# A change to a kernel

A Trainium2 kernel in raw Bass. Each change is traced through the code before it is run; then its result is given, and at the end why.

## The inputs

From the reference program:

~~~python
D_MODEL = 1024
BATCH = 1
SEQ = 512
DEPTH = 1
D_CONV = D_MODEL // 2
CONV_WIDTH = 31
M_INNER = D_MODEL // 2
M_HEADS = 4
M_HEAD_DIM = M_INNER // M_HEADS
QK_CONV_WIDTH = 4
CHUNK = 64
N_GROUPS = 4
E_PER_GROUP = 8
N_EXPERTS = N_GROUPS * E_PER_GROUP
TOP_K = 2
D_EXPERT = D_MODEL // 2
EXPERT_ROWS = 128
RMS_EPS = 1e-6
LN_EPS = 1e-5
IN_WIDTHS = (D_CONV, D_CONV, M_INNER, M_INNER, M_INNER, M_INNER, M_HEADS, M_HEADS, D_MODEL, D_MODEL)
D_IN = 2 * D_CONV + 4 * M_INNER + 2 * M_HEADS + 2 * D_MODEL
DEPTH_2 = 2
N_A_LAYERS = DEPTH_2 // 2
N_B_LAYERS = DEPTH_2 - N_A_LAYERS
A_HEADS = 8
A_DK = 128
A_DV = 128
A_CONV = 4
A_CHUNK = 64
A_QK = A_HEADS * A_DK
A_V = A_HEADS * A_DV
A_IN = 2 * A_QK + 2 * A_V + 2 * A_HEADS
B_HEADS = 16
B_KV_HEADS = 4
B_GROUP = B_HEADS // B_KV_HEADS
B_DH = 64
B_WINDOW = 128
B_BLOCK = 128
FFN_DIM = 2816
FFN_CONV = 3
EPS = 1e-6
_drawn_inputs = setup_inputs
def setup_inputs(seed=0):
    out = dict(first_inputs(seed))
    for name, value in second_inputs(seed + 1).items():
        if name != "x":
            out[name + "_2"] = value
    return out
def setup_inputs(seed=0):
    import zlib
    import numpy as np
    out = dict(_drawn_inputs(seed))
    spreads = {}
    factors = {'g_norm1': 6.671,
     'conv_dw_b': 5.256,
     'conv_ln_g': 8.0,
     'conv_ln_b': 6.669,
     'qk_conv_b': 7.338,
     'm_norm_g': 8.0,
     'g_norm2': 3.239,
     'b_rg': 8.0,
     'b_re': 8.0,
     'kv_norm_2': 3.631,
     'kv_b_2': 3.668,
     'b_norm_2': 6.147,
     'b_b_q_2': 8.0,
     'b_b_o_2': 9.834,
     'f_conv_b_2': 2.992,
     'b_sinks_2': 7.7}
    for name, (base, spread) in spreads.items():
        noise = np.random.default_rng([zlib.crc32(name.encode()), seed]).standard_normal(out[name].shape)
        drawn = base * np.exp(spread * noise) if base else spread * noise
        out[name] = __import__('jax').numpy.asarray(drawn.astype(out[name].dtype))
    for name, factor in factors.items():
        out[name] = (out[name] * factor).astype(out[name].dtype)
    return out
~~~

## The kernel

This version passes the check below. Parts that the changes do not touch are left out, as marked.

~~~python
from contextlib import ExitStack
import numpy as np
import concourse.bass as bass
from concourse import mybir
ALU = mybir.AluOpType
ACT = mybir.ActivationFunctionType
AX = mybir.AxisListType.X
F32 = mybir.dt.float32
F32R = mybir.dt.float32r
I32 = mybir.dt.int32
P = 128
D = 1024
# ... lines 13 to 55 left out
CONSTS = [("ident", P), ("ones", P), ("after", P), ("tri_strict", P), ("tri_incl", P),
# ... lines 57 to 105 left out
def build(nc, xt_in, wada, wall, wexp, w_if, w_router, w_ab, vecs, rows, b_if, cst_in, ints, att_bias, out_t):
# ... lines 107 to 110 left out
    with ctx:
        def sb(name, shape, dt=F32):
            return ctx.enter_context(nc.sbuf_tensor(name, shape, dt))
# ... lines 114 to 118 left out
        PS = ctx.enter_context(nc.psum_tensor("PS", [P, 8, 512], F32))
# ... lines 120 to 154 left out
        ident, ones = C("ident"), C("ones")
# ... lines 156 to 164 left out
        both = sb("both", [P, NG + E])
# ... lines 166 to 185 left out
        rs = [carve(NT) for _ in range(14)]
        r4 = [carve(NT, NG) for _ in range(3)]
        r8 = [carve(NT, EPG) for _ in range(5)]
        asg = [carve(NT, E) for _ in range(6)]
        onehot = [carve(NT, PAIR_ROWS) for _ in range(FIXED)]
        key = [carve(NT, 2) for _ in range(FIXED)]
# ... lines 192 to 194 left out
        er = [carve(E) for _ in range(10)]
# ... lines 196 to 199 left out
        posi = sb("posi", [P, 2, NT], I32)
# ... lines 201 to 327 left out
        def _(sp):
# ... lines 329 to 406 left out
                downs(before)
                rwait(sp, S("m_pc"), done + m_done(-1, 1))
                gates(1, second)
                rwait(sp, S("m_pc"), done + m_done(-1, 3))
                up_second(first[1])
                rwait(sp, S("m_pc"), done + m_done(-1, 5))
                downs(first)
                up_first(1, second[0])
            with sp.Fori(AHEAD, n) as d:
                done = 2 * PRODUCTS * d
                before, first, second = experts(2 * d - 1), experts(2 * d), experts(2 * d + 1)
                rwait(sp, S("m_pc"), done + m_done(-2, 3))
                up_second(before[1])
                rwait(sp, S("m_pc"), done + m_done(-2, 5))
                downs(before)
                gates(0, first)
                up_first(0, first[0])
                rwait(sp, S("m_pc"), done + m_done(-1, 3))
                up_second(first[1])
                rwait(sp, S("m_pc"), done + m_done(-1, 5))
                downs(first)
                gates(1, second)
                up_first(1, second[0])
            last = experts(2 * m + 1)
            rwait(sp, S("m_pc"), 2 * PRODUCTS * m + m_done(0, 3))
            up_second(last[1])
            rwait(sp, S("m_pc"), 2 * PRODUCTS * m + m_done(0, 5))
            downs(last)
            rwait(sp, S("m_sg"), 8 * n)
            for q in range(2):
                rwait(sp, S(f"xg{q}"), rows_in_at(None, n))
            sp.dma_start(wab[:], w_ab).then_inc(S("small2"), 16)
            for u in range(NU1, NU1 + 2):
                sp.dma_start(ring[:, u % 2], wall[u]).then_inc(S(f"unit{u % 2}"), 16)
            rwait(sp, S("sc0"), 32 * n + 16 * NT)
            sp.wait_ge(S("sc1"), 16 * (RESTS + NT))
            rwait(sp, S("m_pc"), 2 * PRODUCTS * n)
            for t in range(NT):
                sp.dma_start(A[:, 4 * t:4 * t + 4, :], y_asg.rearrange("(t p c) d -> t p (c d)", p=P, c=2)[t]).then_inc(S(f"to_A{t}"), 16)
            def load(u):
                if UNITS[u] in ("a_in7", "a_out0"):
                    sp.wait_ge(S("mm"), UNIT_USED[UNITS[u - 1]])
                    slot = 0
                else:
                    sp.wait_ge(S("mm"), UNIT_USED[UNITS[u - 2]])
                    slot = u % 2
                sp.dma_start(ring[:, slot], wall[u]).then_inc(S(f"unit{u % 2}"), 16)
            def load_up(layer):
                u0 = UIDX[f"up{layer}_0"]
                load(u0)
                load(u0 + 1)
                with sp.Fori(0, (FU - 3) // 2) as i:
                    for j in range(2):
                        sp.wait_ge(S("mm"), 8 * i + UNIT_USED[UNITS[u0 + j]])
                        sp.dma_start(ring[:, (u0 + j) % 2], wall[bass.ds(2 * i + u0 + 2 + j, 1)].rearrange("a p k n -> p (a k) n")).then_inc(S(f"unit{(u0 + j) % 2}"), 16)
                load(u0 + FU - 1)
            for u in range(NU1 + 2, UIDX["up0_0"]):
                if u == UIDX["a_out1"]:
                    sp.wait_ge(S("d_sm"), 2 * (NT - 1))
                load(u)
            load_up(0)
            for u in range(UIDX["down0_0"], UIDX["w_q1"] + 1):
                load(u)
            sp.wait_ge(S("xt"), 40)
            sp.dma_start(A[:, 12:20, :], att_bias.rearrange("p a b -> p (a b)").rearrange("p (a b) -> p a b", b=512)).then_inc(S("bias"), 16)
            for u in range(UIDX["w_q1"] + 1, UIDX["up1_0"]):
                load(u)
            load_up(1)
            for u in range(UIDX["down1_0"], NU):
                load(u)
            for q in range(NT):
                sp.wait_ge(S("h"), KD + q + 1)
                sp.dma_start(out_t[q], out_rows[:, q]).then_inc(S("out"), 16)
            sp.wait_ge(S("out"), 16 * NT)
# ... lines 481 to 486 stand in the diff
                freed(pe, g - 2)
                w = ring[:, unit_slot(name)]
                for j in range(4):
                    for k in range(k_tiles):
                        last = mm(PS[:, 4 * (g % 2) + j, :], w[:, k0 + k, j * P:(j + 1) * P], rhs(k), start=k == 0, stop=k == k_tiles - 1)
                    last.then_inc(S("mm"), 1)
            def wait_h(n):
                pe.wait_ge(S("h"), KD * (n + 1))
            def norm(n, bank):
                for k in range(KD):
                    pe.wait_ge(S("sq"), sq_count(n) + k + 1)
                    mm(PS[:, bank, :], ones, sq[:, k % 2, :], start=k == 0, stop=k == KD - 1).then_inc(S("sq_used"), 1)
            def norm_quarters(n):
                for k in range(KD):
                    g = QUARTER * (k % 4)
                    pe.wait_ge(S("sq"), sq_count(n) + k + 1)
                    last = mm(PS[g:g + QUARTER, NORM_BANK[n], :], ones[:, 0:QUARTER], A[:, k, :], start=k < 4, stop=k >= 4)
                last.then_inc(S("sq_used"), 1)
            def norm_total(n):
                pe.wait_ge(S("sq"), sq_count(n + 1))
                mm(PS[:, NORM_BANK[n], :], ones, sq[:, 0, :], start=True, stop=True).then_inc(S("sq_used"), 1)
            pe.wait_ge(S("small"), 32)
            norm(0, 0)
            def ada_rows(a):
                pe.wait_ge(S(ada_sem(a)), 16 * (1 if a < 4 else a // 2))
                w = ada_place(a)
                if 2 <= a < 6:
                    pe.wait_ge(S("ada_ev"), a - 1)
                for k in range(KD):
                    g = QUARTER * (k % 4)
                    last = mm(PS[g:g + QUARTER, ada_bank(a), :], sil_rows[:, k, :], w[:, k, :], start=k < 4, stop=k >= 4)
                last.then_inc(S("ada_row"), 1)
            def ada_cols(a, bank):
                if a < 6:
                    pe.wait_ge(S("ada_ev"), a + 1)
                else:
                    pe.wait_ge(S("ada_used"), a - 5)
                for j in range(4):
                    last = mm(PS[:, bank, 4 * a + j:4 * a + j + 1], ada_sums(a)[:, j * P:(j + 1) * P], ones[:, 0:1], start=True, stop=True)
                last.then_inc(S("ada_sum"), 1)
# ... lines 527 to 533 stand in the diff
                return mm(out, w[1], x_[0], start=False, stop=last_)
            def wait_split(n):
                pe.wait_ge(S("h_lo"), KD * (n + 1 + (MIX_SETS if n else 0)))
            for k in range(KD):
                pe.wait_ge(S("h_lo"), k + 1)
                last = product(PS[0:64, 4, :], (wif_hi[:, k, :], wif_lo[:, k, :]), (x_r[:, k, :], h_r[:, k, :]), k == 0, k == KD - 1)
            last.then_inc(S("if_mm"), 1)
            ada_rows(4)
            def v_rows():
                pe.wait_ge(S("ev_act"), 36)
                for t in range(NT):
                    for hd in range(MH):
                        last = nc.tensor.transpose(PS[:, t, hd * P:(hd + 1) * P], A[:, 16 + hd, t * P:(t + 1) * P], ident)
                last.then_inc(S("gT_mm"), 1)
            def conv_mean():
                pe.wait_ge(S("ev_act"), 38)
                pe.wait_ge(S("cv"), CT)
                for i in range(CT):
                    last = mm(PS[:, 0, :], ones, A[:, 40 + i, :], start=i == 0, stop=i == CT - 1)
                last.then_inc(S("cl_mm"), 1)
            def conv_var():
                for i in range(CT):
                    pe.wait_ge(S("cl_sq"), i + 1)
                    last = mm(PS[:, 3, :], ones, A[:, 4 + i, :], start=i == 0, stop=i == CT - 1)
                last.then_inc(S("cl_mm"), 1)
            def gate_columns():
                pe.wait_ge(S("g_rows"), 1)
                for t in range(NT):
                    last = nc.tensor.transpose(PS[:, 2, 256 + 4 * t:260 + 4 * t], gr[5][:, t * P:(t + 1) * P], ident[0:4, 0:4])
                last.then_inc(S("gT_mm"), 1)
            for g in range(10):
                if g == 1:
                    pe.wait_ge(S("if_ev"), 2)
                freed(pe, g - 2)
                for j in range(4):
                    p = 4 * g + j
                    if (g, j) in MOD_AT:
                        pe.wait_ge(S("mod_ev"), 2 + MOD_AT.index((g, j)))
                    pe.wait_ge(S("w_lo"), p + 1)
                    for k in range(KD):
                        last = product(PS[:, 4 * (g % 2) + j, :], (in_hi(p)[:, k, :], ring_r[:, g % 2, k, j * P:(j + 1) * P]),
                                       (x_r[:, k, :], h_r[:, k, :]), k == 0, k == KD - 1)
                    last.then_inc(S("mm"), 1)
                    if j < 2 and g in (0, 2, 4, 8):
                        n = (0, 2, 4, 8).index(g)
                        ada_cols(4 + 2 * n + j, MOD_BANK[n])
                    if p == 0:
                        ada_rows(5)
                    if p == 36:
                        v_rows()
                    if p == 37:
                        conv_mean()
                        gate_columns()
                    if p == 38:
                        conv_var()
            pe.wait_ge(S("g_rows"), 2)
            pe.wait_ge(S("em"), 3)
            pe.wait_ge(S("gT_ev"), 1)
            def head_maxima(hd):
                mm(PS[:, 4, :], max_of[:, hd * P:(hd + 1) * P], max_rows, start=True, stop=True).then_inc(S("ml_s"), 1)
            def head_scores(hd):
                pe.wait_ge(S("qk"), 2 * hd + 2)
                for s in range(NT):
                    mm(score_place(s), A[:, 48 + hd, s * P:(s + 1) * P], A[:, 44 + hd, s * P:T], start=True, stop=True).then_inc(S("ml_s"), 1)
            pe.wait_ge(S("ev_act"), 39)
            head_maxima(0)
            head_scores(0)
            pe.wait_ge(S("ev_act"), 41)
            for hd in range(MH):
                if hd == 1:
                    pe.wait_ge(S("cl_ev"), 1)
                if hd >= 2:
                    pe.wait_ge(S("ml_ad"), hd - 1)
                for s in range(NT):
                    pe.wait_ge(S("ml_p"), NT * hd + s + 1)
# ... lines 609 to 621 left out
                    mm(PS[:, 4 + hd, :], inverse_of[:, hd * P:(hd + 1) * P], inverse_hi, start=True, stop=False)
                    mm(PS[:, 4 + hd, :], inverse_of[:, hd * P:(hd + 1) * P], inverse_lo, start=False, stop=True).then_inc(S("ml_n"), 1)
            def head_means():
                for hd in range(MH):
                    pe.wait_ge(S("ml_h"), 1 + hd + 1)
                    mm(PS[:, 4 + hd, :], ones, A[:, 8 + hd, :], start=True, stop=True).then_inc(S("ml_mu"), 1)
            def head_vars():
                for hd in range(MH):
                    pe.wait_ge(S("ml_sq"), hd + 1)
                    mm(PS[:, 4 + hd, :], ones, A[:, 12 + hd, :], start=True, stop=True).then_inc(S("ml_var"), 1)
            def out_tile_of(q, u_hi, u_lo):
                slot, ks, cols = out_piece(q)
                pe.wait_ge(S("w_lo"), PIECES_IN + q + 1)
                w_lo = ring_r[:, slot, ks, cols]
                for k in range(CT):
                    last = product(PS[:, mix_bank(q), :], (out_hi(q)[:, k, :], w_lo[:, k, :]), (u_hi(k), u_lo(k)), k == 0, k == CT - 1)
                last.then_inc(S("mm"), 1)
            pe.wait_ge(S("h_lo"), KD + CT)
            for q in range(8):
                if q == 2:
                    inverse_rows()
                    head_means()
                if q == 3:
                    head_vars()
                if q >= 4:
                    pe.wait_ge(S("ev_dve"), q - 3)
                out_tile_of(q, lambda k: h_r[:, k, :], lambda k: h_hi_r[:, 2 + k, :])
            pe.wait_ge(S("ml_std"), MH)
            pe.wait_ge(S("h_lo"), 2 * KD)
            for q in range(8, 16):
                if q >= 12:
                    pe.wait_ge(S("ev_dve"), q - 7)
                out_tile_of(q, lambda k: hid_r[:, 16 + k, :], lambda k: hid_r[:, 8 + k, :])
            def router_logits(ks):
                for k in ks:
                    pe.wait_ge(S("xt"), k + 1)
                    last = mm(PS[HALF * (k % 2):HALF * (k % 2 + 1), 4, :], wg[:, k, :], x[:, k, :], start=k < 2, stop=k >= KD - 2)
                return last
            def square_sums(ks):
                for k in ks:
                    g = QUARTER * (k % 4)
                    pe.wait_ge(S("sq"), sq_count(1) + k + 1)
                    last = mm(PS[g:g + QUARTER, 5, :], ones[:, 0:QUARTER], x2[k], start=k < 4, stop=k >= 4)
                return last
            for p in range(KD):
                if p == KD - 1:
                    pe.wait_ge(S("wg"), 5)
                    pe.wait_ge(S("xt"), KD - 2)
                    mm(PS[:, 7, 0:NG + E], ones, wshift[:, 0, 0:NG + E], start=True, stop=True).then_inc(S("logits"), 1)
                    router_logits(range(KD - 2))
                    square_sums(range(4))
                pe.wait_ge(S("ev_dve"), p + 9)
                pe.wait_ge(S("w_lo"), PIECES_IN + 16 + p + 1)
                for k in range(KD):
                    if p == 0:
                        pe.wait_ge(S("h_lo"), 2 * KD + k + 1)
                    last = product(PS[:, mix_bank(16 + p), :], (in_hi(p)[:, k, :], ring_r[:, unit_slot(f"w_out{p // 4}"), k, (p % 4) * P:(p % 4 + 1) * P]),
                                   (merged_hi(k), a_r(24 + k)[:, 0, :]), k == 0, k == KD - 1)
                last.then_inc(S("mm"), 1)
            router_logits(range(KD - 2, KD)).then_inc(S("logits"), 1)
            square_sums(range(4, KD)).then_inc(S("logits"), 1)
            pe.wait_ge(S("eps"), 8)
            pe.wait_ge(S("rexp"), 1)
            for t in range(NT):
                last = mm(PS[:, 6, 64 * t:64 * t + NG + E], lgT[:, t * P:(t + 1) * P], both[:], start=True, stop=True)
            last.then_inc(S("logits"), 1)
            pe.wait_ge(S("rg"), 1)
            for t in range(NT):
                last = mm(PS[:, 7, 64 + t:65 + t], sums_q[:, t * P:(t + 1) * P], ones[:, 0:1], start=True, stop=True)
            last.then_inc(S("logits"), 1)
            def tokens_T(t):
                if t >= 2:
                    pe.wait_ge(S("ht_ev"), t - 1)
                for k in range(KD):
                    last = nc.tensor.transpose(PS[:, 2 * (t % 2) + k // 4, (k % 4) * P:(k % 4 + 1) * P], x[:, k, t * P:(t + 1) * P], ident)
# ... lines 697 to 706 stand in the diff
                    for lo, n, e, bank in ((0, HALF, 0, 5), (HALF, HALF, 1, 5), (P, QUARTER, 0, 4)):
                        v = 4 * (NT * f + t) + 2 * e
                        last = mm(PS[lo % P:lo % P + n, bank + 2 * f, 0:2], onehot[f][:, t, lo:lo + n], C("mine")[:, v:v + 2], start=t == 0, stop=t == NT - 1)
                last.then_inc(S("rank"), 1)
            pe.wait_ge(S("ht_ev"), NT)
            def rows_T(q, count, rest):
                pe.wait_ge(S(f"xg{q}"), count)
                for k in range(KD):
                    last = nc.tensor.transpose(PS[:, k // 4, (k % 4) * P:(k % 4 + 1) * P], xg[q][0][:, k // 4, (k % 4) * P:(k % 4 + 1) * P], ident)
                last.then_inc(S("m_tr"), 1 if rest else 2)
                if not rest:
                    return
                for k in range(KD):
                    last = nc.tensor.transpose(PS[:, 2, k * QUARTER:(k + 1) * QUARTER], xg[q][1][:, k // 4, (k % 4) * P:(k % 4 + 1) * P], ident[QUARTER * q:QUARTER * (q + 1), QUARTER * q:QUARTER * (q + 1)])
                last.then_inc(S("m_tr"), 1)
            def main_of(bank, w, steps):
                for k in range(KD):
                    for j in range(2):
                        last = mm(PS[HALF * j:HALF * (j + 1), bank, :], x_main[:, k // 4, (k % 4) * P + HALF * j:(k % 4) * P + HALF * (j + 1)],
                                  w[j][:, k, :], start=k == 0, stop=k == KD - 1)
                last.then_inc(S("m_pc"), steps)
            def rest_of(w):
                for k in range(KD):
                    for half in range(2):
                        g = HALF * (k % 2) + QUARTER * half
                        last = mm(PS[g:g + QUARTER, 5, 0:256], x_rest[:, k * QUARTER:(k + 1) * QUARTER], w[0][:, k, 256 * half:256 * (half + 1)],
                                  start=k < 2, stop=k >= KD - 2)
                last.then_inc(S("m_pc"), 1)
            def gate_and_up(d, q, rest):
                steps = 1 if rest else 2
                pe.wait_ge(S(f"wg{q}"), 32 * d + 32)
                pe.wait_ge(S("m_x"), 4 * d + (2 * q + 1))
                main_of(3, moe_gate[q], steps)
                if rest:
                    pe.wait_ge(S("m_x"), 4 * d + (2 * q + 2))
                    pe.wait_ge(S("m_y1"), 2 * d + (q + 1))
                    rest_of(moe_gate[q])
                pe.wait_ge(S(f"wu0{q}"), 16 * d + 16)
                pe.wait_ge(S("wu1"), 32 * d + 16 * (q + 1))
                main_of(4, moe_up[q], steps)
                if rest:
                    pe.wait_ge(S("m_h"), 8 * d + (4 * q + 1))
                    rest_of(moe_up[q])
                pe.wait_ge(S("m_h"), 8 * d + (4 * q + 2))
                for k in range(4):
                    last = nc.tensor.transpose(PS[:, 3, k * P:(k + 1) * P], hid_main[:, k * P:(k + 1) * P], ident)
                last.then_inc(S("m_tr"), 1 if rest else 2)
            def rest_T(d, q):
                pe.wait_ge(S("m_h"), 8 * d + (4 * q + 4))
                for k in range(2):
                    last = nc.tensor.transpose(PS[:, 4, k * HALF:(k + 1) * HALF], hid_rest[:, k * P:(k + 1) * P], ident[0:HALF, 0:HALF])
                last.then_inc(S("m_tr"), 1)
            def down(d, q, rest):
                pe.wait_ge(S("m_ht"), 2 * d + (q + 1))
                pe.wait_ge(S("m_y0"), 2 * d + (q + 1))
                for j in range(2):
                    pe.wait_ge(S(f"wd{j}"), 32 * d + 16 * (q + 1))
                for half in range(2):
                    for k in range(4):
                        for j in range(2):
                            last = mm(PS[HALF * j:HALF * (j + 1), 6 + half, :], hT_main[:, k * P + HALF * j:k * P + HALF * (j + 1)],
                                      moe_dn[j][:, 4 * half + k, :], start=k == 0, stop=k == 3)
                last.then_inc(S("m_pc"), 1 if rest else 2)
                if not rest:
                    return
                pe.wait_ge(S("m_hr"), 2 * d + (q + 1))
                for k in range(4):
                    at = HALF * (k % 2) + QUARTER * (k // 2)
                    for t in range(4):
# ... lines 776 to 782 stand in the diff
                rows_T(1 - q, rows_in_at(p + 1), p + 1 < RESTS)
                rest_T(d, q)
                down(d, q, True)
            n = doubles(pe)
            with pe.Fori(RESTS // 2, n) as d:
                for q in range(2):
# ... lines 789 to 794 stand in the diff
                    last = nc.tensor.transpose(PS[:, k, t * P:(t + 1) * P], A[:, 16 + 2 * t + k // 4, (k % 4) * P:(k % 4 + 1) * P], ident)
                    if t == NT - 1:
                        last.then_inc(S("yT"), 1)
            def w_split(slot, k, cols):
                return w_hi_r[:, k, cols], ring_r[:, slot, k, cols]
            def h_split(k):
                return h_hi_r[:, k, :], h_r[:, k, :]
            def hb_split(k):
                return hb_hi_r[:, k, :], top_r[:, k, :]
            def sgroup(g, rhs, frees=False, sums=None, emptied=None):
                name = GROUPS[g][0][0]
                freed(pe, g - 2)
                for j in range(4):
                    pe.wait_ge(S("w_lo"), split_count(UIDX[name], j))
                    if g == G_WQ and j == 3:
                        pe.wait_ge(S("rT"), 1)
                    if emptied is not None:
                        pe.wait_ge(S("l_ev"), emptied + j + 1)
                    for k in range(KD):
                        last = product(PS[:, 4 * (g % 2) + j, :], w_split(unit_slot(name), k, slice(j * P, (j + 1) * P)), rhs(k), k == 0, k == KD - 1)
                        if frees and j == 3 and k < KD - 1:
                            last.then_inc(S("h_free"), 1)
                    last.then_inc(S("mm"), 1)
                    if sums is not None:
                        pe.wait_ge(S("ev_dve"), EMPTIED[g - 1][1] - 4 + j + 1)
                        pe.wait_ge(S("l_sq"), sums + j + 1)
                        mm(PS[:, 4 * ((g + 1) % 2) + j, :], ones, sq[:, (sums + j) % 2, :], start=True, stop=True).then_inc(S("l_mm"), 1)
            def first_tile(g, split, n):
                name = GROUPS[g][0][0]
                freed(pe, g - 2)
                pe.wait_ge(S("w_lo"), split_count(UIDX[name], 0))
                for k in range(KD):
                    pe.wait_ge(S("h_lo"), KD * (split + MIX_SETS) + k + 1)
                    last = product(PS[:, 4 * (g % 2), :], w_split(unit_slot(name), k, slice(0, P)), h_split(k), k == 0, k == KD - 1)
                last.then_inc(S("mm"), 1)
                freed(pe, g - 1)
                norm_quarters(n)
                other_tiles(g, range(1, 2))
                norm_total(n)
            def some_tiles(g, rhs, tiles):
                name = GROUPS[g][0][0]
                for j in tiles:
                    pe.wait_ge(S("w_lo"), split_count(UIDX[name], j))
                    if g == G_WQ and j == 3:
                        pe.wait_ge(S("rT"), 1)
                    for k in range(KD):
                        last = product(PS[:, 4 * (g % 2) + j, :], w_split(unit_slot(name), k, slice(j * P, (j + 1) * P)), rhs(k), k == 0, k == KD - 1)
                    last.then_inc(S("mm"), 1)
            def other_tiles(g, tiles):
                name = GROUPS[g][0][0]
                for j in tiles:
                    pe.wait_ge(S("w_lo"), split_count(UIDX[name], j))
                    for k in range(KD):
                        last = product(PS[:, 4 * (g % 2) + j, :], w_split(unit_slot(name), k, slice(j * P, (j + 1) * P)), h_split(k), k == 0, k == KD - 1)
                    last.then_inc(S("mm"), 1)
            def a_tile(m, ks=range(KD)):
                pe.wait_ge(S("w_lo"), split_count(NU1 + m // 4, m % 4))
                for k in ks:
                    last = product(PS[:, m, :], w_split(unit_slot(UNITS[NU1 + m // 4]), k, slice((m % 4) * P, (m % 4 + 1) * P)), h_split(k), k == 0, k == KD - 1)
                if ks[-1] == KD - 1:
                    last.then_inc(S("mm"), 1)
            FIRST_KS, LAST_KS = range(KD // 2), range(KD // 2, KD)
            for k in range(KD):
                if k == 5:
                    norm_quarters(2)
                if k == 6:
                    norm_total(2)
                pe.wait_ge(S("h_lo"), KD * (1 + MIX_SETS) + k + 1)
                for m in range(min(k + 1, 4)):
                    if k == m:
                        pe.wait_ge(S("w_lo"), split_count(NU1, m))
                    for kk in range(0 if k == m else k, k + 1):
                        last = product(PS[:, m, :], w_split(unit_slot(UNITS[NU1]), kk, slice(m * P, (m + 1) * P)), h_split(kk), kk == 0, kk == KD - 1)
                    if k == KD - 1:
                        last.then_inc(S("mm"), 1)
# ... lines 870 to 873 left out
            gate_rows(FIRST_KS)
            norm_quarters(3)
            gate_rows(LAST_KS[:1])
            norm_total(3)
            gate_rows(LAST_KS[1:]).then_inc(S("ab_mm"), 1)
            pe.wait_ge(S("ab_ev"), 1)
            a_tile(4)
            pe.wait_ge(S("ab_ev"), 2)
            for t in range(NT):
                last = nc.tensor.transpose(PS[:, 7, 16 * t:16 * t + 16], ab_rows[:, t * P:(t + 1) * P], ident[0:2 * DH, 0:2 * DH])
            last.then_inc(S("ab_mm"), 1)
            a_tile(5)
            pe.wait_ge(S("std"), 4)
            a_tile(6)
            pe.wait_ge(S("ab_ev"), 3)
            a_tile(7)
            for g in range(2, 7):
                sgroup(G_AIN + g, h_split, sums=4 * (g - 2) if g < 6 else None, emptied=4 * (g - 3) if 3 <= g < 7 else None)
            freed(pe, G_AIN + 5)
            pe.wait_ge(S("l_ev"), 16)
            pe.wait_ge(S("g"), 1)
            for c in range(NT):
                last = mm(PS[:, 7, 8 * c:8 * c + 8], C("tri_incl"), dl[1][:, c, :], start=True, stop=True)
            last.then_inc(S("gc_mm"), 1)
            pe.wait_ge(S("a_silu"), 24)
            for t in range(NT):
                if t == 1:
                    pe.wait_ge(S("gc"), 1)
                if t >= 2:
                    pe.wait_ge(S("vt"), t - 1)
                for hd in range(DH):
                    last = nc.tensor.transpose(PS[:, 4 + 2 * (t % 2) + hd // 4, (hd % 4) * P:(hd % 4 + 1) * P], A[:, 46 + hd, t * P:(t + 1) * P], ident)
                last.then_inc(S("vk_mm"), 1)
            def heads(bank, lhs, rhs, sets=(0, 1)):
                for hd in range(4 * sets[0], 4 * sets[-1] + 4):
                    last = mm(PS[:, bank + hd // 4, (hd % 4) * P:(hd % 4 + 1) * P], lhs(hd), rhs(hd), start=True, stop=True)
                return last
            def row_sums(c):
                heads(6 * ((c + 1) % 2), lambda hd: dl[1][:, c, hd:hd + 1].broadcast_to([P, P]), lambda hd: C("tri_incl")).then_inc(S("d_gc"), 1)
            freed(pe, G_AIN + 6)
            pe.wait_ge(S("l_n"), 16)
            for t in range(NT):
                if t == 2:
                    pe.wait_ge(S("vt"), NT)
                    row_sums(0)
                if t >= 2:
                    pe.wait_ge(S("kt"), t - 1)
                for hd in range(DH):
                    last = nc.tensor.transpose(PS[:, 2 * (t % 2) + hd // 4, (hd % 4) * P:(hd % 4 + 1) * P], A[:, 8 + hd, t * P:(t + 1) * P], ident)
                last.then_inc(S("vk_mm"), 1)
            pe.wait_ge(S("kt"), NT - 1)
            row_sums(1)
            pe.wait_ge(S("kt"), NT)
            for c in range(NT):
                cols = slice(c * P, (c + 1) * P)
                if c + 2 < NT:
                    pe.wait_ge(S("d_arg"), c + 1)
                    row_sums(c + 2)
                if c:
                    pe.wait_ge(S("d_ua"), 2 * c - 1)
                heads(2, lambda hd: A[:, 8 + hd, cols], lambda hd: A[:, 8 + hd, cols]).then_inc(S("d_kk"), 1)
                if c:
                    pe.wait_ge(S("d_ua"), 2 * c)
                heads(4, lambda hd: A[:, 8 + hd, cols], lambda hd: A[:, hd, cols]).then_inc(S("d_kk"), 1)
            pe.wait_ge(S("wg"), 7)
            pe.wait_ge(S("d_arg"), NT)
            for j, bank in enumerate(LATE_BANKS):
                for k in range(KD):
                    last = mm(PS[:, bank, :], ring[:, 0, k, j * P:(j + 1) * P], x[:, k, :], start=k == 0, stop=k == KD - 1)
                last.then_inc(S("mm"), 1)
            pe.wait_ge(S("d_ua"), 2 * NT)
            freed(pe, G_AIN + 7)
            pe.wait_ge(S("d_X"), 1)
            for c in range(NT):
                for hd in range(DH):
# ... lines 949 to 965 stand in the diff
                pe.wait_ge(S("d_lv"), c + 1)
# ... lines 967 to 978 stand in the diff
                if c >= 2:
                    pe.wait_ge(S("d_la"), 3 * NT + c)
                heads(2 * (c % 2), lambda hd: k_exp[c][:, hd, :], lambda hd: inv[c][:, hd, :]).then_inc(S("d_lm"), 1)
            def o_transposed(c):
                pe.wait_ge(S("o"), 2 * c + 1)
                for hd in range(DH):
                    last = nc.tensor.transpose(PS[:, 2 * (c % 2) + hd // 4, (hd % 4) * P:(hd % 4 + 1) * P], o_tok[:, hd, :], ident)
                last.then_inc(S("d_ot"), 1)
            pe.wait_ge(S("d_qk"), 2 * NT + 2)
            for c in range(NT):
                cols = slice(c * P, (c + 1) * P)
                o = 2 * (c % 2)
                if c == 0:
                    for s in range(2):
                        heads(4, lambda hd: inv[0][:, hd, :], lambda hd: v_tok[0][:, hd, :], (s,)).then_inc(S("d_um"), 1)
                    pe.wait_ge(S("d_la"), 4 * NT + 1)
                else:
                    for s in range(2):
                        pe.wait_ge(S("d_S"), 2 * (c - 1) + s + 1)
                        for hd in range(4 * s, 4 * s + 4):
                            out = PS[:, 4 + s, (hd % 4) * P:(hd % 4 + 1) * P]
                            mm(out, inv[c][:, hd, :], v_tok[c][:, hd, :], start=True, stop=False)
                            last = mm(out, kw[:, hd, cols], inv[c - 1][:, hd, :], start=False, stop=True)
                        last.then_inc(S("d_um"), 1)
                for s in range(2):
                    pe.wait_ge(S("d_vs"), 2 * c + s + 1)
                    if c + 1 < NT:
                        heads(6, lambda hd: k_tok[c][:, hd, :], lambda hd: sq[:, s, (hd % 4) * P:(hd % 4 + 1) * P], (s,)).then_inc(S("d_sm"), 1)
                if c >= 2:
                    pe.wait_ge(S("o"), 2 * c - 2)
                for s in range(2):
                    for hd in range(4 * s, 4 * s + 4):
                        out = PS[:, o + s, (hd % 4) * P:(hd % 4 + 1) * P]
                        if c:
                            mm(out, q_dec[:, hd, cols], inv[c - 1][:, hd, :], start=True, stop=False)
                        last = mm(out, attn[c][:, hd, :], sq[:, s, (hd % 4) * P:(hd % 4 + 1) * P], start=not c, stop=True)
                    last.then_inc(S("d_om"), 1)
                if c:
                    o_transposed(c - 1)
            def o_split(k, cols=slice(0, T)):
                return hid_r[:, k, cols], h_r[:, k, cols]
            def out_part(j, half, ks):
                cols = slice(256 * half, 256 * half + 256)
                for k in ks:
                    last = product(PS[:, 4 * (G_AOUT % 2) + j, cols], w_split(unit_slot("a_out0"), k, slice(j * P, (j + 1) * P)), o_split(k, cols), k == 0, k == KD - 1)
                return last
            pe.wait_ge(S("o"), 2 * NT - 2)
            pe.wait_ge(S("h_lo"), KD * (2 + MIX_SETS) + 4)
            pe.wait_ge(S("w_lo"), split_count(UIDX["a_out0"], 1))
            freed(pe, G_AOUT - 2)
            out_part(0, 0, range(4))
            o_transposed(NT - 1)
            out_part(0, 0, range(4, KD))
            out_part(1, 0, range(KD))
            wait_split(2)
            for j in range(2):
                out_part(j, 1, range(KD)).then_inc(S("mm"), 1)
            for j in range(2, 4):
                pe.wait_ge(S("w_lo"), split_count(UIDX["a_out0"], j))
                for k in range(KD):
                    last = product(PS[:, 4 * (G_AOUT % 2) + j, :], w_split(unit_slot("a_out0"), k, slice(j * P, (j + 1) * P)), o_split(k), k == 0, k == KD - 1)
                last.then_inc(S("mm"), 1)
            sgroup(G_AOUT + 1, o_split, frees=True)
            def ffn(layer, g_up, g_dn, split, n):
                u0 = UIDX[f"up{layer}_0"]
                first_tile(g_up, split, n)
                other_tiles(g_up, range(2, 4))
                pe.wait_ge(S("std"), n + 1)
                sgroup(g_up + 1, h_split)
                with pe.Fori(0, (FU - 3) // 2) as i:
                    for j in range(2):
                        pe.wait_ge(S("ev_dve"), 8 * i + EMPTIED[g_up + j][1])
                        for t in range(4):
                            pe.wait_ge(S("w_lo"), 8 * i + split_count(u0 + 2 + j, t))
                            for k in range(KD):
# ... lines 1054 to 1056 left out
                for m in range(2):
                    g = g_dn + m
                    freed(pe, g - 2)
                    for ui in range(3):
                        u = UIDX[f"down{layer}_{3 * m + ui}"]
# ... lines 1062 to 1083 left out
            for t in range(NT):
                last = mm(PS[:, 3, t:t + 1], rstd[0:1, t * P:(t + 1) * P], ones[0:1, 0:1], start=True, stop=True)
# ... lines 1086 to 1098 left out
            def weights_T(u):
# ... lines 1100 to 1102 left out
                for i in range(4):
                    for kk in range(0 if u // KVH else 1, 2):
                        n = 2 * i + kk
                        last = nc.tensor.transpose(PS[:, 4 + n // 4, (n % 4) * P:(n % 4 + 1) * P], A[:, p_at(u) + n // 4, (n % 4) * P:(n % 4 + 1) * P], ident)
# ... lines 1107 to 1118 left out
            def rows_out(u):
                pe.wait_ge(S("at_on"), u + 1)
                for i in range(2):
                    last = nc.tensor.transpose(PS[:, 6 + u % 2, 256 + i * P:256 + (i + 1) * P], o_rows(u)[:, i * P:(i + 1) * P], ident)
# ... lines 1123 to 1159 left out
            for q in range(NT):
                mm(PS[:, 4 + q, 0:P], ones, squares[:, 0, q * P:(q + 1) * P], start=True, stop=False)
            for q in range(NT):
                pe.wait_ge(S("sq"), sq_count(7) + KD - 1 + q + 1)
                mm(PS[:, 4 + q, 0:P], ones, squares[:, KD - 1, q * P:(q + 1) * P], start=False, stop=True).then_inc(S("sq_used"), 1)
        @block.scalar
        def _(act):
# ... lines 1167 to 1254 left out
                    act.wait_ge(S("mm"), out_tile(q - 4))
# ... lines 1256 to 1386 left out
                    act.wait_ge(S("mm"), tile_done(u - 1, j) if free_count is None else free_count)
# ... lines 1388 to 1565 left out
            def ffn(layer, g_up):
# ... lines 1567 to 1589 left out
                act.wait_ge(S("mm"), UNIT_USED[f"up{layer}_{FU - 1}"])
                hidden(range(13, FT))
                for u in range(5):
                    for j in range(4):
                        w_hi(UIDX[f"down{layer}_{u}"] + 1, j)
# ... lines 1595 to 1664 left out
        def _(dve):
# ... lines 1666 to 1737 left out
            any_rows = ident[0:SPLIT_ROWS].rearrange("p (a b) -> p a b", a=1).broadcast_to([SPLIT_ROWS, MH, P])
            link(tt(max_rows.rearrange("p (a b) -> p a b", b=P), any_rows, any_rows, ALU.subtract))
            tt(max_of.rearrange("p (a b) -> p a b", b=P), ident[0:SPLIT_ROWS, 0:4].rearrange("p (a b) -> p a b", b=1).broadcast_to([SPLIT_ROWS, MH, P]),
               ident[0:SPLIT_ROWS, 32:36].rearrange("p (a b) -> p a b", b=1).broadcast_to([SPLIT_ROWS, MH, P]), ALU.add)
# ... lines 1742 to 1786 left out
            cp(group_of.rearrange("p (a b) -> p a b", b=QUARTER), ident[0:4, 0:4].rearrange("p (a b) -> p a b", b=1).broadcast_to([4, MH, QUARTER])).then_inc(S("em"), 1)
# ... lines 1788 to 1827 left out
            cp(inverse_of.rearrange("p (a b) -> p a b", b=P), ident.rearrange("p (a b) -> p a b", b=QUARTER)[:, :, 0:1].broadcast_to([P, MH, P]))
# ... lines 1829 to 1846 left out
                dve.wait_ge(S("mm"), out_tile(q))
# ... lines 1848 to 1914 left out
            tt(both[:], ident[:, 0:NG + E], ident[:, HALF:HALF + NG + E], ALU.add).then_inc(S("eps"), 1)
# ... lines 1916 to 2254 left out
            def ffn(layer, g_up, g_dn):
# ... lines 2256 to 2295 left out
                for m in range(2):
                    u = UIDX[f"down{layer}_{3 * m}"]
# ... lines 2298 to 2410 left out
        def _(pool):
# ... lines 2412 to 2498 left out
def pack(I):
# ... lines 2500 to 2502 left out
    def put(name, *slabs):
        o = 0
        for s in slabs:
            wall[UIDX[name], :, o:o + s.shape[1]] = s
            o += s.shape[1]
# ... lines 2508 to 2522 left out
    for l in range(2):
        up, dn = g["f_w_up_2"][l], g["f_w_down_2"][l]
        for i in range(FU):
            u = np.concatenate([slab(up, 0, 8, 256 * i, 256), slab(up, 0, 8, FF + 256 * i, 256)], 2)
            put(f"up{l}_{i}", u)
        for m in range(2):
            for i in range(3):
                put(f"down{l}_{3 * m + i}", slab(dn, 8 * i, 8 if i < 2 else FT - 16, 512 * m))
# ... lines 2531 to 2547 left out
    vecs = np.concatenate([feat(np.ascontiguousarray(src[n])) for n, _ in VECS], 1)
    assert vecs.shape == (P, NVEC)
# ... lines 2550 to 2555 left out
    cst = np.concatenate([np.eye(P), np.ones((P, P)), np.where(f < p, NEG, 0.0), (p < f) * 1.0, (p <= f) * 1.0,
# ... lines 2557 to 2568 left out
def kernel(**inputs):
# ... lines 2570 to 2573 left out
    handles = {name: nc.dram_tensor(name, list(v.shape), mybir.dt.from_np(v.dtype), kind="ExternalInput").ap() for name, v in arrays.items()}
# ... lines 2575 to 2578 left out
~~~

## The check

Each version is built for the chip and then run in the instruction-level simulator with its race detector on. The run must end, and the outputs must be finite and agree with the reference within bounds. A version can fail by a data race, a semaphore race, a deadlock, NaN or inf, wrong values, a read of memory that it has not written, or a refusal by the build. The simulator fills memory that was never written with NaN and refuses most reads of bytes that still belong to an earlier tile.

## Change 1, to the kernel above

~~~diff
--- before.py
+++ after.py
@@ -481,6 +481,9 @@
         @block.tensor
         def _(pe):
             mm = nc.tensor.matmul
+            def spare(out, n):
+                for _ in range(n):
+                    mm(out, ident[:, 0:out.shape[0]], ones, start=True, stop=True)
             def group(g, k_tiles, rhs, k0=0):
                 name = GROUPS[g][0][0]
                 unit_here(pe, name)
@@ -527,7 +530,9 @@
             pe.wait_ge(S("eps"), 7)
             for a in range(4):
                 ada_rows(a)
+                spare(PS[:, 4, 0:P], 2)
                 ada_cols(a, 1)
+            spare(PS[:, 4, 0:P], 10)
             def product(out, w, x_, first, last_):
                 mm(out, w[0], x_[0], start=first, stop=False)
                 mm(out, w[0], x_[1], start=False, stop=False)
@@ -697,10 +702,12 @@
                 last.then_inc(S("ht_mm"), 1)
             for t in range(NT):
                 tokens_T(t)
+            spare(PS[:, 4, 256:256 + P], 8)
             pe.wait_ge(S("asg"), 1)
             every = asg[2].rearrange("p a b -> p (a b)")
             mm(PS[:, 7, 0:NT * E], ones, every, start=True, stop=True)
             mm(PS[:, 6, 0:NT * E], C("tri_strict"), every, start=True, stop=True).then_inc(S("rank"), 1)
+            spare(PS[:, 4, 256:256 + P], 10)
             for f in range(FIXED):
                 pe.wait_ge(S("rg"), 4 + f)
                 for t in range(NT):
@@ -776,7 +783,9 @@
                         last = mm(PS[QUARTER * t:QUARTER * (t + 1), 5, 256:512], hT_rest[:, at:at + QUARTER],
                                   moe_dn[0][:, 4 * (t // 2) + k, 256 * (t % 2):256 * (t % 2 + 1)], start=k == 0, stop=k == 3)
                 last.then_inc(S("m_pc"), 1)
+            spare(PS[:, 4, 256:256 + P], 13)
             rows_T(0, 32, True)
+            spare(PS[:, 4, 256:256 + P], 7)
             for p in range(RESTS):
                 d, q = p // 2, p % 2
                 gate_and_up(d, q, True)
@@ -789,6 +798,7 @@
                     gate_and_up(d, q, False)
                     rows_T(1 - q, rows_in_at(2 * d + (q + 1), d + q), False)
                     down(d, q, False)
+            spare(PS[:, 2, 0:P], 44)
             for t in range(NT):
                 pe.wait_ge(S("y_sum"), t + 1)
                 for k in range(KD):
@@ -949,17 +959,20 @@
                     for lo in (0, 64):
                         last = mm(PS[lo + 32:lo + 64, c, hd * 32:hd * 32 + 32], inv[c][lo:lo + 32, hd, lo + 32:lo + 64], inv_t[lo:lo + 32, DH * c + hd, 0:32], start=True, stop=True)
                 last.then_inc(S("d_lm"), 1)
+            spare(PS[0:64, 3, 256:384], 7)
             pe.wait_ge(S("d_X"), 3)
             for c in range(NT):
                 pe.wait_ge(S("d_la"), c + 2)
                 for hd in range(DH):
                     for lo in (0, 64):
                         mm(PS[lo:lo + 32, 4 + c, hd * 32:hd * 32 + 32], q5[lo:lo + 64, c, hd * 32:hd * 32 + 32], inv[c][lo:lo + 64, hd, lo + 32:lo + 64], start=True, stop=True)
+                spare(PS[0:64, 3, 256:384], 2)
             pe.wait_ge(S("d_X"), 4)
             for c in range(NT):
                 for hd in range(DH):
                     last = mm(PS[0:64, 4 + c, 256 + hd * 32:288 + hd * 32], inv[c][0:64, hd, 0:64], q5[0:64, c, hd * 32:hd * 32 + 32], start=True, stop=True)
                 last.then_inc(S("d_lm"), 1)
+                spare(PS[0:64, 3, 256:384], 2)
             for c in range(NT):
                 if c == 0:
                     pe.wait_ge(S("d_X"), 5)
@@ -967,12 +980,14 @@
                 for hd in range(DH):
                     last = mm(PS[64:128, c, hd * 64:hd * 64 + 64], inv[c][0:64, hd, 64:128], inv_t[0:64, DH * c + hd, :], start=True, stop=True)
                 last.then_inc(S("d_lm"), 1)
+                spare(PS[0:64, 3, 256:384], 2)
             for c in range(NT):
                 pe.wait_ge(S("d_lv"), NT + c + 1)
                 pe.wait_ge(S("d_la"), NT + 2 * c + 3)
                 for hd in range(DH):
                     last = mm(PS[0:64, 4 + c, hd * 64:hd * 64 + 64], q6[64:128, c, hd * 64:hd * 64 + 64], inv[c][64:128, hd, 64:128], start=True, stop=True)
                 last.then_inc(S("d_lm"), 1)
+                spare(PS[0:64, 3, 256:384], 2)
             pe.wait_ge(S("ke"), NT)
             for c in range(NT):
                 pe.wait_ge(S("d_lv"), 2 * NT + c + 1)
~~~

### Trace

1. Hunks in diff order.
 (a) Defines `spare(out, n)`: n matmuls of `ident[:, 0:out.shape[0]]` by `ones` into `out`, `start=True, stop=True`, no semaphore.
 (b) Two spares per `a` into `PS[:, 4, 0:P]` around the four `ada_rows`, then ten.
 (c) Eight spares into `PS[:, 4, 256:384]` after `tokens_T`, ten after the two rank matmuls.
 (d) Thirteen into the same place before `rows_T(0, 32, True)`, seven after it.
 (e) Forty-four into `PS[:, 2, 0:P]` before the y transposes.
 (f) Inverse phase: `PS[0:64, 3, 256:384]`, 7 after the first `d_lm` block, then 2 per `c` in four loops.

2. Operand legality. For `[128, 128]` outputs the stationary operand is `ident[:, 0:128]`, the moving operand `ones` is 128 wide, and the output is 128 fp32 columns of one bank. For `PS[0:64, ...]` the stationary is 64 columns and output partitions 0 to 63 start at 0. Both operands are fp32 SBUF constants; `norm(0, 0)` already reads `ones` after `pe.wait_ge(S("small"), 32)`. The line loading `ident` is left out, but it heads the same `CONSTS` list. Nothing is refused here.

3. Semaphores. `spare` has no `then_inc`, so no count moves. Existing increments stay on their producing matmuls. No deadlock or semaphore race arises from counts.

4. Hunk (b), bank 4. Does `ada_bank(a)` use bank 4? Its definition is left out. The wait `if 2 <= a < 6: pe.wait_ge(S("ada_ev"), a - 1)` fits reuse with period two. `ada_rows(4)` runs straight after the gate products into `PS[0:64, 4, :]`, with no wait on `if_ev`, so bank 4 as the bank of an even `a` would destroy those products; `ada_rows(5)` likewise runs at p 0, before the `if_ev` wait at g 1. `norm(0, 0)` is in bank 0 and `ada_cols(a, 1)` in bank 1. The product that follows opens with `start` at k 0 and overwrites the spare's values in `PS[0:64, 4, :]`. On the printed lines bank 4 is idle here.

5. Hunk (c), first eight. Bank 4 last held `router_logits`, all 512 columns. Could its evacuation still be running? The matmul `mm(PS[:, 6, 64 * t:...], lgT[...], both[:], ...)` consumes the copied logits behind `eps` 8 and `rexp` 1, and `tokens_T` comes later. The copy out of bank 4 is therefore behind the PE by data dependence. Closed.

6. Hunk (c), ten after `rank`. The two matmuls use banks 7 and 6; their reader touches those. Bank 4 is untouched until the `f` loop, whose bank 4 group is written by the PE itself, and its t 0 matmul has `start=t == 0` after the spares. No accumulation group in bank 4 is open, so clearing written-bits harms nothing.

7. The `f` loop. For f 0 the third tuple `(P, QUARTER, 0, 4)` gives lo 128, n 32: `PS[0:32, 4, 0:2]`, four matmuls over t 0 to 3. Banks for f 0 are 5 and 4; for f 1 they are 7 and 6. After each f, `last.then_inc(S("rank"), 1)`. So another engine, after `rank`, must read `PS[0:32, 4, 0:2]` to get the slot contents that drive the gathers.

8. Hunk (d), thirteen spares. Between the last `rank` increment and these spares the PE has only `pe.wait_ge(S("ht_ev"), NT)`. That semaphore counts evacuations of `tokens_T`: `if t >= 2: pe.wait_ge(S("ht_ev"), t - 1)`. It follows the token transposes, not the rank results. Is the bank 4 read ordered before the spares in some other way? In the earlier version the next bank 4 write is `main_of(4, ...)`, which sits behind `rows_T`'s `pe.wait_ge(S(f"xg{q}"), count)`, and gathered rows can only arrive after the rank results were read. The spares stand ahead of that wait. `pe.wait_ge(S("rg"), 4 + f)` for f 1 could cover the f 0 read only if the reader emits it afterwards; the reader is left out, but what that wait protects is `onehot[1]`, an input.

9. What the overlap does. The spare writes columns 256 to 383 on all four quadrants of bank 4; the reader takes columns 0 to 1 on quadrant 0. No bytes coincide, so no value is replaced. The Trainium skill's PSUM page says a TensorE write and a VectorE or ScalarE access to the same bank and quadrant at once is a `PSUM_COLLISION`, disjoint columns included, and that guarding must be by bank and quadrant. Column 256 is therefore no protection. Thirteen back-to-back matmuls right behind the producer make the overlap likely.

10. Hunk (d), seven. `rows_T(0, 32, True)` waited for `xg0` at 32, so the index reads are past. `main_of(4, ...)` then overwrites with `start=k == 0`. Closed.

11. Hunk (e). Bank 2 was last written by the `rest` branch of `rows_T`, used only for the first `RESTS` passes. Its copy is waited on through `m_x` `4 * d + (2 * q + 2)` before `rest_of` reads `x_rest`. The double loop calls `rows_T` with `False`, writing banks 0 and 1. The later y transposes overwrite bank 2. Closed.

12. Hunk (f), first seven. The block before writes `PS[lo + 32:lo + 64, c, hd * 32:...]` for c 0 to 3, with lo 0 and 64: at c 3 that is bank 3, partitions 32 to 63 and 96 to 127, columns 0 to 255, then `d_lm`. The reader takes bank 3 after that increment. The spares follow at once with no wait, on bank 3, partitions 0 to 63: quadrant 1 is common. Bytes are disjoint, the bank and quadrant are not.

13. Hunk (f), per-c spares. In the loop after `d_X` 3, c 0 waits `d_la` 2, c 3 waits `d_la` 5. If those four values track the four bank copies, the c 0 spare writes bank 3 while its copy (count 5) is pending. The later loop writing `PS[64:128, c, ...]` uses quadrants 2 and 3 of bank 3, against spares in 0 and 1, so that pair is separate. Loops into banks 4 to 7 leave bank 3 alone. No live byte of bank 3 is overwritten at any of these sites.

14. Weighing. Values stay intact everywhere, counts are unchanged, and operands are legal. The fault is same-bank access without order: first met at the thirteen spares of hunk (d) against the read of `PS[0:32, 4, 0:2]`, then again in bank 3 quadrant 1 at hunk (f). The reader lines are left out, so an ordering through `rg` or `ht_ev` remains possible at the first site, though the second has no intervening wait at all. The forecast is a PSUM bank conflict reported as a data race.

Verdict before the run: it fails with a data race (chance of passing: 36 in 100).

### Result

The version failed with a data race.

~~~text
PsumBankConflict: PSUM bank conflict (core 0): PE WRITE(PS) and the earlier DVE READ(PS) both use PSUM bank 4, partitions 0-31, and nothing orders them: the earlier instruction is DVE instruction #475 and engine PE is only synchronized with DVE instructions through #473.
Prior Instruction I-11786 : DVE TensorTensor out=[dt.int32@idx_set+2:[[8, 32], [1, 2]]] in=[dt.float32@PS_set+2048:[[4096, 32], [1, 2]], dt.float32@cst_set+828:[[862, 32], [1, 2]]] op=AluOpType.add  update:S[posi]++1
Current Instruction I-2659 :  PE Matmult wait:S[ht_ev]>=4 out=[dt.float32@PS_set+2304:[[4096, 128], [1, 128]]] in=[dt.float32@cst_set+128:[[862, 128], [1, 128]], dt.float32@cst_set:[[862, 128], [1, 128]]] start_tensor_calc=True stop_tensor_calc=True tile_size=(128, 128) tile_position=(0, 0) 
~~~

## Trying a fix

Steps 8 and 9 found it: I-2659 is the first of the thirteen spares on bank 4, waiting only on `ht_ev` 4, and DVE #475, which increments `posi`, reads that bank's partitions 0-31, past the #473 ordered before PE. Steps 12 and 13 name the same slip in bank 3.

~~~diff
--- before.py
+++ after.py
@@ -784,7 +784,7 @@
                                   moe_dn[0][:, 4 * (t // 2) + k, 256 * (t % 2):256 * (t % 2 + 1)], start=k == 0, stop=k == 3)
                 last.then_inc(S("m_pc"), 1)
-            spare(PS[:, 4, 256:256 + P], 13)
+            spare(PS[:, 3, 256:256 + P], 13)
             rows_T(0, 32, True)
-            spare(PS[:, 4, 256:256 + P], 7)
+            spare(PS[:, 3, 256:256 + P], 7)
             for p in range(RESTS):
                 d, q = p // 2, p % 2
@@ -960,5 +960,5 @@
                         last = mm(PS[lo + 32:lo + 64, c, hd * 32:hd * 32 + 32], inv[c][lo:lo + 32, hd, lo + 32:lo + 64], inv_t[lo:lo + 32, DH * c + hd, 0:32], start=True, stop=True)
                 last.then_inc(S("d_lm"), 1)
-            spare(PS[0:64, 3, 256:384], 7)
+            spare(PS[0:64, 4, 256:384], 7)
             pe.wait_ge(S("d_X"), 3)
             for c in range(NT):
@@ -967,5 +967,5 @@
                     for lo in (0, 64):
                         mm(PS[lo:lo + 32, 4 + c, hd * 32:hd * 32 + 32], q5[lo:lo + 64, c, hd * 32:hd * 32 + 32], inv[c][lo:lo + 64, hd, lo + 32:lo + 64], start=True, stop=True)
-                spare(PS[0:64, 3, 256:384], 2)
+                spare(PS[0:32, 4 + c, 256:384], 2)
             pe.wait_ge(S("d_X"), 4)
             for c in range(NT):
~~~

`ht_ev` 4 already orders the token copies out of bank 3, and `main_of(3, ...)` is its next writer. In the inverse phase bank 4 should be free after `d_ua` 8; in the next loop bank `4 + c`, quadrant 0, was just written by the PE and gets no increment before the third loop overwrites those columns. The remaining bank 3 spares rest on `d_la` 5 covering the last copy, which is likely but in left-out lines. No count moves. Chance of passing: 83 in 100.

The patched version passed the check.

The run confirms that nothing is left for the check to refuse; the patched version was not run on a chip. The patch cures the fault by choice of bank and adds no wait. It gives up only 32 of the 64 stationary columns in one loop's spares. By step 10, moving the seven after `rows_T` was not needed, as the wait on `xg0` covers them; that rests on the left-out gather lines, and no run tested it. The inverse-phase moves rest on left-out readers, and no run tested them alone.

## Why change 1 failed

The deciding rule is in the message and the Trainium skill's PSUM page: order by bank and quadrant, not by address. That page measured a TensorE write against a VectorE read at disjoint columns raising `PSUM_COLLISION`, and colliding readers mostly getting wrong data, less of it for small footprints, so an overlap on a chip can do harm. Before the change the next write to bank 4, in `main_of(4, ...)`, stood behind the `xg0` wait of `rows_T` and the `m_x` wait of `gate_and_up`; the thirteen spares stood ahead of both.

The trace in hindsight. Steps 7 to 9 decided it and hold: a bank and quadrant shared at different columns, with only `ht_ev` in between. Step 14's "Values stay intact everywhere" is too broad: the spares overwrite no live byte, but on a chip a colliding read can return wrong data.

The result settles the doubt of steps 8 and 14 whether `rg` or `ht_ev` might cover the f 0 read: they do not. Step 4 (`ada_bank`) and step 5 (the copy of the logits) rested partly on left-out lines; the patched version keeps those spares and passes, so the simulator found no conflict there.

Steps 12 and 13 named a second conflict, in bank 3 quadrant 1, relying on an unseen reader. No run showed it: the first fault stopped the check, and the patched version has those spares at `PS[0:64, 4, 256:384]` and `PS[0:32, 4 + c, 256:384]`. Whether the old places would have failed stays open.

To carry over. When filler matmuls are added to a PSUM bank, find the reads and writes of that bank and quadrant by other engines, before and after the filler, and name what orders each of them against it. Unused columns are no protection, and a wait on another evacuation counts only if that evacuation is itself ordered after the access in question.
